# A change to a kernel

A Trainium2 kernel in raw Bass. Each change is traced through the code before it is run; then its result is given, and at the end why.

## The inputs

From the reference program:

~~~python
D_MODEL = 1024
BATCH = 1
SEQ = 256
DEPTH = 1
DEC_BATCH = 8
DEC_SEQ = 8
PAST_LEN = 2048
PAGE_SIZE = 128
SSD_D_INNER = D_MODEL
SSD_HEADDIM = 64
SSD_HEADS = SSD_D_INNER // SSD_HEADDIM
SSD_GROUPS = 2
SSD_STATE = 128
SSD_CONV = 4
SSD_CHUNK = 128
SSD_CONV_DIM = SSD_D_INNER + 2 * SSD_GROUPS * SSD_STATE
S5_WIDTH = D_MODEL
S5_GROUP = 16
S5_GROUPS = S5_WIDTH // S5_GROUP
S5_STATE = 64
IN_PROJ_SPLITS = (
    SSD_D_INNER,
    SSD_D_INNER + SSD_CONV_DIM,
    SSD_D_INNER + SSD_CONV_DIM + SSD_HEADS,
    SSD_D_INNER + SSD_CONV_DIM + SSD_HEADS + S5_WIDTH,
    SSD_D_INNER + SSD_CONV_DIM + SSD_HEADS + S5_WIDTH + D_MODEL,
)
IN_PROJ_DIM = SSD_D_INNER + SSD_CONV_DIM + SSD_HEADS + S5_WIDTH + 2 * D_MODEL
MEM_LEN = 256
MEM_HEADS = 4
MEM_HEAD_DIM = D_MODEL // MEM_HEADS
MOE_GROUPS = 4
MOE_EXPERTS_PER_GROUP = 8
MOE_TOP_K = 2
MOE_D_FF = D_MODEL // 2
NORM_EPS = 1e-6
kernel_name = 'hybrid_ssd_s5_memxattn_hmoe_step'
~~~

The reference program's inputs, by name, type and shape:

~~~text
x_prompt: float32 [1, 256, 1024]
x_sample: float32 [8, 8, 1024]
state_conv: float32 [1, 8, 3, 1536]
state_ssd: float32 [1, 8, 16, 64, 128]
state_s5_re: float32 [1, 8, 64, 64]
state_s5_im: float32 [1, 8, 64, 64]
cache_mem_k: float32 [1, 8, 256, 4, 256]
cache_mem_v: float32 [1, 8, 256, 4, 256]
mem_prompt: float32 [1, 256, 1024]
norm_mix_g: float32 [1, 1024]
w_in: float32 [1, 1024, 5648]
conv_w: float32 [1, 4, 1536]
conv_b: float32 [1, 1536]
ssd_dt_bias: float32 [1, 16]
ssd_a_log: float32 [1, 16]
ssd_d: float32 [1, 16]
ssd_norm_g: float32 [1, 1024]
w_ssd_branch: float32 [1, 1024, 1024]
s5_lambda_re: float32 [1, 64, 64]
s5_lambda_im: float32 [1, 64, 64]
s5_log_step: float32 [1, 64]
s5_b_re: float32 [1, 64, 64, 16]
s5_b_im: float32 [1, 64, 64, 16]
s5_c_re: float32 [1, 64, 16, 64]
s5_c_im: float32 [1, 64, 16, 64]
s5_d: float32 [1, 1024]
w_glu: float32 [1, 1024, 2048]
b_glu: float32 [1, 2048]
w_mix_out: float32 [1, 1024, 1024]
norm_mem_q_g: float32 [1, 1024]
norm_mem_kv_g: float32 [1, 1024]
w_mem_q: float32 [1, 1024, 1024]
w_mem_k: float32 [1, 1024, 1024]
w_mem_v: float32 [1, 1024, 1024]
w_mem_o: float32 [1, 1024, 1024]
norm_ffn_g: float32 [1, 1024]
w_router_group: float32 [1, 1024, 4]
b_router_group: float32 [1, 4]
w_router_expert: float32 [1, 1024, 32]
b_router_expert: float32 [1, 32]
w_exp_gate: float32 [1, 4, 8, 1024, 512]
w_exp_up: float32 [1, 4, 8, 1024, 512]
w_exp_down: float32 [1, 4, 8, 512, 1024]
norm_final_g: float32 [1024]
~~~

## The kernel

This version passes the check below. Parts that the changes do not touch are left out, as marked.

~~~python
from contextlib import ExitStack
import concourse.bass as bass
from concourse import mybir
F32 = mybir.dt.float32
F32R = mybir.dt.float32r
I32 = mybir.dt.int32
ACT = mybir.ActivationFunctionType
ALU = mybir.AluOpType
AX = mybir.AxisListType
P = 128
D = 1024
KT = D // P
NP, NS = 256, 64
T = NP + NS
NB, LS = 8, 8
ROWS = (128, 128, 64)
NC = 3
# ... lines 18 to 22 left out
NST = S5G * S5N // P
MEM, MH, MD = 256, 4, 256
# ... lines 25 to 29 left out
CH = 2048
RAW = 6
PAIR = 4
# ... lines 33 to 37 left out
RING = 6
STAT_SLOTS = 2
SPLIT_AT = 3 * 4096
Q = LS
NCK = T // Q
# ... lines 43 to 45 left out
V_MIX, V_SSD, V_Q, V_KV, V_FFN, V_D5, V_GLU, V_CW, V_CB = 0, 8, 16, 24, 32, 40, 48, 64, 112
BLOCKS = (
# ... lines 48 to 71 left out
    + [f"mv{m}" for m in range(4)]
)
LATE = {5: ["dtT"], 7: ["dt3"], 9: ["cs"]}
# ... lines 75 to 83 stand in the diff
    for m in range(CT):
        j += [f"xbc{m}"] + LATE.get(m, [])
    j += ["ye0", "yo0", "ye1", "yo1", "kk0", "kk1"]
    for ft in range(KT):
        j.append(f"fy{ft}")
# ... lines 89 to 109 left out
    j += [f"ga{m}" for m in range(4)] + ["ssy"]
    j += [f"ga{m}" for m in range(4, KT)] + [f"sb{m}" for m in range(KT)] + [f"gb{m}" for m in range(KT)]
    for h in range(2):
# ... lines 113 to 132 stand in the diff
    j += ["lg", "rk"]
    return j
PLAN = plan()
RB = 6
BANK = {job: (n % RB, n // RB) for n, job in enumerate(PLAN)}
assert len(BANK) == len(PLAN)
# ... lines 139 to 149 stand in the diff
def layer(nc, a, o):
    ctx = ExitStack()
    with ctx:
        def sb(name, shape, dt=F32):
            return ctx.enter_context(nc.sbuf_tensor(name, shape, dt))
        def sem(name):
            return ctx.enter_context(nc.semaphore(name))
        ring_at = (nc.sbuf_base + 31) // 32 * 32
        ring = sb("ring", [P, RING * 4096])
# ... lines 159 to 167 left out
        slots = [ring[:, 4096 * i:4096 * (i + 1)] for i in range(RING)]
        def w(at, *dims):
            n = 1
            for d in dims:
                n *= d
            v = work[:, at:at + n]
            return view(v, dims)
# ... lines 175 to 180 left out
        def view(v, dims):
            names = "abcd"[:len(dims)]
            if len(dims) == 1:
                return v
            kw = {names[i]: dims[i] for i in range(len(dims) - 1)}
            return v.rearrange(f"p ({' '.join(names)}) -> p {' '.join(names)}", **kw)
# ... lines 187 to 189 left out
        before = sb("before", [P, P])
# ... lines 191 to 211 left out
        ss = sb("ss", [P, 5])
# ... lines 213 to 220 left out
        psum = [ctx.enter_context(nc.psum_tensor(f"bank{i}", [P, 512], F32)) for i in range(8)]
# ... lines 222 to 226 left out
        def bank(job):
            return psum[BANK[job][0]]
        def got(eng, job):
            b, turn = BANK[job]
            eng.wait_ge(full[b], turn + 1)
        def done(eng, job):
            b, turn = BANK[job]
            eng.wait_ge(free[b], turn + 1)
        def emptied(ins, job):
            ins.then_inc(free[BANK[job][0]], 1)
# ... lines 237 to 241 left out
        def unit_of(name, half=0):
            return 2 * (BIDX[name] - SPLIT0) + half
        block = ctx.enter_context(nc.Block())
        xt = r(0, NC, D)
        hnT = w(0, KT, T)
        u5T = w(2560, Q, KT, NCK)
        kT = w(5120, KT, MEM)
        vm = w(7168, 2, D)
# ... lines 250 to 259 left out
        mnT = w(13056, KT, MEM)
# ... lines 261 to 266 left out
        memraw = view(ring[:, 21504:23552], (2, D))
# ... lines 268 to 275 left out
        bb = w(21760, 2, NST, S5K)
# ... lines 277 to 319 left out
        def op(at):
            return view(ops[at][:, :], (KT, T))
        hn_hi, hn_lo = op(18176), op(0)
        yb_hi, yb_lo = op(9216), op(13056)
        u5_hi, u5_lo = (view(ops[at][:, :], (Q, KT, NCK)) for at in (13056, 2560))
        mrg_hi, mrg_lo = op(0), op(15616)
        q_hi, q_lo = op(15360), op(0)
        ao_hi, ao_lo = op(0), op(15360)
# ... lines 328 to 340 stand in the diff
        pgT = w(3456, T)
        ysum = w(4608, D)
        tT = w(11008, KT, T)
        xhi, xlo = (view(xsplit[:, D * i:D * (i + 1)], (KT, P)) for i in range(2))
# ... lines 345 to 350 left out
        whi = [wsplit[:, 2 * CH * i:2 * CH * i + CH] for i in range(PAIR)]
        wlo = [wsplit[:, 2 * CH * i + CH:2 * CH * (i + 1)] for i in range(PAIR)]
# ... lines 353 to 361 left out
        def load_passes(eng):
            eng.wait_ge(s["npass"], 1)
            return eng.value_load(np_i[0:1, 0:1], min_val=1, max_val=NC)
        def squares(act, n0):
            for c in range(NC):
                R = ROWS[c]
                act.activation(hn2[0][0:R], h[0:R, c], ACT.Square, accum_out=ss[0:R, c:c + 1]).then_inc(s["ss"], 1)
                act.wait_ge(s["ss"], n0 + c + 1)
# ... lines 370 to 372 left out
        def _(sp):
            sp.dma_start(xt[:, 0:2, :], a["x_prompt"][0].rearrange("(c p) d -> p c d", p=P)).then_inc(s["ld_x"], 16)
            sp.dma_start(xt[0:NS, 2, :], a["x_sample"].rearrange("b l d -> (b l) d")).then_inc(s["ld_x"], 16)
            sp.dma_start(memraw, a["mem_prompt"][0].rearrange("(c p) d -> p c d", p=P)).then_inc(s["ld_mem"], 16)
            def load_block(n):
                name, weight, c0 = BLOCKS[n]
                m = n - STAT_SLOTS
                if m >= SPLIT0:
                    sp.wait_ge(s["wlo"], 2 * (m - SPLIT0) + 2)
                elif m >= 0:
                    got(sp, LAST[BLOCKS[m][0]])
                sp.dma_start(slots[n % STAT_SLOTS].rearrange("p (k n) -> p k n", k=KT), wblock(weight, c0)).then_inc(
# ... lines 385 to 390 stand in the diff
            load_block(1)
            for ri, name in enumerate(("state_s5_re", "state_s5_im")):
                small(st_nat[:, ri], a[name][0].rearrange("(r b) (s h) n -> (b s) r (h n)", r=2, h=2), "ld_s5")
            small(cv_nat[0:3 * NB], a["state_conv"][0].rearrange("b t n -> (b t) n"), "ld_s5")
            for ri, name in enumerate(("s5_c_re", "s5_c_im")):
                for h_ in range(2):
# ... lines 397 to 416 left out
            for t in range(KT):
# ... lines 418 to 422 left out
                if t >= 4:
                    sp.wait_ge(s[f"out_st{t % 4}"], 16 * (t // 4))
                sp.dma_start(hbuf[t % 4], a["state_ssd"][0].rearrange("b (t h) p n -> t (h p) b n", h=2)[t]).then_inc(
                    s[f"ld_st{t % 4}"], 16)
            for n in range(BIDX["ga1"], len(BLOCKS)):
                load_block(n)
                if BLOCKS[n][0] == "gb1":
# ... lines 430 to 448 stand in the diff
                sp.sem_inc(s[name], v)
            def load_chunk(g, skip, two, pos):
                x, part, half = CHUNKS[pos]
                slot, ex = pos % RAW, 2 * two + x
                if part < 2:
                    src = a[("w_exp_gate", "w_exp_up")[part]][0, skip:][bass.ds(g, 1), ex, 512 * half:512 * (half + 1)]
                else:
                    src = a["w_exp_down"][0, skip:][bass.ds(g, 1), ex, 256 * half:256 * (half + 1)]
                sp.dma_start(raw[slot].rearrange("p (k n) -> p k n", k=4 if part < 2 else 2),
                             src.rearrange("g (k p) f -> p (g k) f", p=P)).then_inc(raw_in[slot], 16)
# ... lines 459 to 467 left out
            npass = load_passes(sp)
# ... lines 469 to 473 left out
            sp.dma_start(gfin, a["norm_final_g"].rearrange("(a d) -> a d", a=1).to_broadcast([P, D])).then_inc(s["ld_fin"], 16)
        @block.gpsimd
        def _(pool):
            n = [0]
            def q(ins):
                n[0] += 1
                ins.then_inc(s["pool"], 1)
                pool.wait_ge(s["pool"], n[0])
# ... lines 482 to 553 left out
            pool.dma_start(o["ssdp"][0, 0].rearrange("(t h) p n -> (h p) t n", h=2), hlo).then_inc(s["out_hl"], 16)
# ... lines 555 to 564 left out
        def _(act):
            n = [0]
            def q(ins):
                n[0] += 1
                ins.then_inc(s["act"], 1)
                act.wait_ge(s["act"], n[0])
            def rows(dst, src, sem_):
                act.dma_start(dst, src).then_inc(s[sem_], 16)
# ... lines 573 to 582 left out
            def root(use, cols=slice(0, NC)):
                act.wait_ge(s["var"], use + 1)
                act.activation(rs0[:, cols], var[:, cols], ACT.Sqrt).then_inc(s["rs0"], 1)
            act.wait_ge(s["consts"], 1)
            act.wait_ge(s["ld_x"], 32)
            for c in range(NC):
                R = ROWS[c]
                act.activation(junk[0:R], xt[0:R, c], ACT.Square, accum_out=ss[0:R, c:c + 1]).then_inc(s["ss"], 1)
                act.wait_ge(s["ss"], c + 1)
            root(0)
            act.wait_ge(s["ld_mem"], 16)
            for c in range(2):
                act.activation(junk, memraw[:, c], ACT.Square, accum_out=ss[:, 3 + c:4 + c]).then_inc(s["ss"], 1)
                act.wait_ge(s["ss"], 4 + c)
            root(1, slice(NC, NC + 2))
            act.wait_ge(s["s5w"], 1)
            act.activation(s5p[:, 0], lam[:, 2 * NST:3 * NST], ACT.Exp).then_inc(s["s5c"], 1)
            act.wait_ge(s["s5w"], 2)
            act.activation(s5p[:, 3], s5p[:, 1], ACT.Exp).then_inc(s["s5c"], 1)
            act.activation(s5p[:, 0], s5p[:, 1], ACT.Exp, scale=float(Q))
            act.wait_ge(s["s5w"], 3)
            act.activation(e[:, 0, 1], s5p[:, 6], ACT.Sin)
            act.activation(e[:, 0, 0], s5p[:, 7], ACT.Sin).then_inc(s["s5c"], 1)
            for m in range(KT):
                got(act, f"u5{m}")
                emptied(act.activation(u5T[:, :, m], by_chunk(bank(f"u5{m}")[:, 0:T]), ACT.Copy), f"u5{m}")
            got(act, "s5h")
            emptied(act.activation(h0s.rearrange("p r b s -> p (r b s)"), bank("s5h")[:, 0:512], ACT.Copy), "s5h")
# ... lines 611 to 648 left out
            def conv_in(m):
# ... lines 650 to 653 left out
                dst = cvin[m % 2]
# ... lines 655 to 657 left out
            def conv_silu(m):
# ... lines 659 to 661 left out
                src = v[:, 256:344].rearrange("p (b l) -> p b l", b=NB)[:, :, 3:11]
# ... lines 663 to 751 left out
            def split_unit(u):
                if u < UNITS:
                    n = SPLIT0 + u // 2
                    act.wait_ge(w_in_sem[n % STAT_SLOTS], loads(n))
                    if u >= 2:
                        got(act, UNIT_LAST[u - 2])
                    act.activation(uhi[u % 2], unit_raw(u), ACT.Copy).then_inc(s["whi"], 1)
# ... lines 759 to 779 left out
            for m in range(KT):
# ... lines 781 to 785 left out
                if m == 6:
                    for k in range(KT):
                        act.wait_ge(s["yn"], k + 1)
                        act.activation(yb_hi[:, k], y[:, k], ACT.Copy).then_inc(s["yb_hi"], 1)
# ... lines 790 to 793 left out
            for m in range(KT):
# ... lines 795 to 798 left out
                if m == 2:
                    done(act, "fy7")
                    act.activation(u5_hi, u5T, ACT.Copy).then_inc(s["u5_hi"], 1)
            def merged_hi(m):
                act.wait_ge(s["glu_used"], m + 1)
                act.activation(mrg_hi[:, m], mrg[:, m], ACT.Copy).then_inc(s["mrg_hi"], 1)
            for m in range(KT):
                if m % 4 == 0:
                    if m:
                        act.wait_ge(s["glu_used"], m)
                    for k in range(m, m + 4):
# ... lines 810 to 812 left out
                        emptied(act.activation(by_chunk(val[:, k - m]), bank(f"gv{k}")[:, 0:T].rearrange("p (j c) -> p j c", j=Q), ACT.Identity,
                                               bias=vec[:, V_GLU + k:V_GLU + k + 1]), f"gv{k}")
# ... lines 815 to 817 left out
                if m >= 2:
                    act.wait_ge(s["glu_used"], m - 1)
# ... lines 820 to 823 left out
            for i in range(4):
                split_unit(unit_of("mx0") + i + 1)
            done(act, f"mx3{NC - 1}")
            squares(act, 5)
            root(2)
            for c in range(NC):
                for hf in range(2):
# ... lines 831 to 846 stand in the diff
                    if b >= 2 and i == 0:
# ... lines 848 to 883 stand in the diff
            squares(act, 8)
            root(3)
            def chunk_hi(pos, turn):
                act.wait_ge(raw_in[pos % RAW], turn)
                act.activation(whi[pos % PAIR], raw[pos % RAW], ACT.Copy).then_inc(s["hi"], 1)
            for pos in range(AHEAD):
                chunk_hi(pos, 16)
            act.wait_ge(s["rt_a"], 1)
            act.activation(rt[:, 2, :, 0:NG], rt[:, 1, :, 0:NG], ACT.Exp).then_inc(s["rt_e"], 1)
            act.wait_ge(s["rt_a"], 2)
            act.activation(rt[:, 12, :, 0:1], rt[:, 11, :, 0:1], ACT.Exp).then_inc(s["rt_e"], 1)
            npass = load_passes(act)
            with act.Fori(0, npass) as rr:
# ... lines 897 to 902 left out
                def slots_in(grp, g, skip):
                    act.wait_ge(s["gx_full"], grp * 3 + 3)
                    act.activation(pgT, psum[5][:, 0:T], ACT.Copy)
                    act.activation(cg[:, NE * skip:][:, bass.ds(g * NE, NE)], psum[5][:, T:T + NE], ACT.Copy).then_inc(s["gx_free"], 1)
                def group(g, last):
                    grp = rr * NG + g
                    base = grp * GCH
                    for two in range(NE // 2):
                        b2 = base + two * NCH
                        def silu(x):
                            act.wait_ge(s["chunk_done"], b2 + (2, 6)[x] + CD0)
                            act.activation(sil[x], psum[x][:, :], ACT.Silu).then_inc(s["sil"], 1)
                        def ht(x):
                            act.wait_ge(s["t_full"], grp * NE + 2 * two + x + 1)
                            act.activation(hthi[x].rearrange("p j n -> p (j n)"), psum[4][:, :], ACT.Copy).then_inc(s["hthi"], 1)
# ... lines 918 to 944 left out
        def _(pe):
            at = [0]
            def take(job):
                assert PLAN[at[0]] == job, (PLAN[at[0]], job)
                at[0] += 1
                b, turn = BANK[job]
                if turn:
                    pe.wait_ge(free[b], turn)
                return psum[b]
            def end(ins, job):
                ins.then_inc(full[BANK[job][0]], 1)
            def tr(out, in_, rows=P):
                return nc.tensor.transpose(out, in_, ident[0:rows, 0:rows])
# ... lines 958 to 979 left out
            pe.wait_ge(s["ld_par"], 16 * 13)
# ... lines 981 to 985 left out
            def norm_in(i, kind, c):
                R = ROWS[c] if kind == "x" else P
                pe.wait_ge(s["xn"], i + 1)
                for hf in range(2):
                    b = take(f"{kind}{c}{hf}")
                    for j in range(4):
                        ins = tr(b[:, P * j:P * j + R], xn[i % 2][0:R, P * (4 * hf + j):P * (4 * hf + j + 1)], R)
                    end(ins, f"{kind}{c}{hf}")
            for c in range(NC):
                norm_in(c, "x", c)
# ... lines 996 to 1002 stand in the diff
            pe.wait_ge(s["ld_s5"], 16 * 7)
            b = take("s5h")
            for ri in range(2):
                for k in range(2):
                    ins = tr(b[:, 256 * ri + P * k:256 * ri + P * (k + 1)], st_nat[:, ri, k])
# ... lines 1008 to 1021 left out
            def chunk_in(i):
# ... lines 1023 to 1028 left out
                for st in range(4 * i, 4 * i + 4):
                    for ri in range(2):
                        for h_ in range(2):
                            c0 = NCK * (4 * ri + st % 4)
# ... lines 1033 to 1165 left out
            for c in range(NC):
                R, c0 = ROWS[c], P * c
# ... lines 1168 to 1203 left out
            for i in range(4):
# ... lines 1205 to 1207 left out
                for t in (2 * i, 2 * i + 1):
                    b = take(f"yi{t}")
                    pe.wait_ge(s["mt"], 3 * i + 3)
                    for c in range(NC):
                        R, mt = ROWS[c], dm[i % 2][c]
                        for q_ in range(2):
                            hd = 2 * t + q_
# ... lines 1215 to 1241 left out
            def proj_split(kind, m, hi_, lo_, ready=None):
                job, u = f"{kind}{m}", unit_of(f"{kind}{m // 4}", m % 4 // 2)
                b = take(job)
                pe.wait_ge(s["wlo"], u + 1)
                for k in range(KT):
                    if ready:
                        pe.wait_ge(s[ready], k + 1)
                    wh, wl = (v[u % 2][:, k, P * (m % 2):P * (m % 2 + 1)] for v in (uhi, ulo))
                    nc.tensor.matmul(b[:, 0:T], wh, hi_[:, k], start=(k == 0), stop=False)
                    nc.tensor.matmul(b[:, 0:T], wh, lo_[:, k], start=False, stop=False)
                    ins = nc.tensor.matmul(b[:, 0:T], wl, hi_[:, k], start=False, stop=(k == KT - 1))
                end(ins, job)
# ... lines 1254 to 1273 left out
            pe.wait_ge(s["yb_lo"], KT)
# ... lines 1275 to 1278 left out
            pe.wait_ge(s["u5_lo"], 1)
# ... lines 1280 to 1283 left out
            pe.wait_ge(s["mrg_lo"], KT)
# ... lines 1285 to 1287 left out
            def norm_tr(kind, use):
                for c in range(NC):
                    R = ROWS[c]
                    pe.wait_ge(s["hn2"], 3 * use + c + 1)
                    for hf in range(2):
                        b = take(f"{kind}{c}{hf}")
                        src = hn2[c % 2] if kind == "hq" else tn[:, c]
                        for j in range(4):
                            ins = tr(b[:, P * j:P * j + R], src[0:R, P * (4 * hf + j):P * (4 * hf + j + 1)], R)
                        end(ins, f"{kind}{c}{hf}")
                done(pe, f"{kind}20")
# ... lines 1299 to 1337 stand in the diff
                        for m in range(2):
# ... lines 1339 to 1349 stand in the diff
                        ins = nc.tensor.matmul(psum[6][32 * hd:32 * hd + LS, 0:MEM], qT[:, 2 * hd + k, cols],
                                               kbT[bb % 2][:, 2 * hd + k], start=(k == 0), stop=(k == 1))
                ins.then_inc(s["sb_full"], 1)
            def sample_out(bb):
                b = take(f"ot{bb}")
                pe.wait_ge(s["osb"], bb + 1)
# ... lines 1356 to 1391 stand in the diff
            for c in range(NC):
                R = ROWS[c]
                for k in range(KT):
# ... lines 1395 to 1398 left out
            pe.wait_ge(s["rt_oh"], 1)
# ... lines 1400 to 1412 left out
            npass = load_passes(pe)
# ... lines 1414 to 1506 left out
        def _(dve):
            n = [0]
            def q(ins):
                n[0] += 1
                ins.then_inc(s["dve"], 1)
                dve.wait_ge(s["dve"], n[0])
            TT, TS, STT = dve.tensor_tensor, dve.tensor_scalar, dve.scalar_tensor_tensor
            def root(use, cols=slice(0, NC)):
                TS(var[:, cols], ss[:, cols], 1.0 / D, EPS, ALU.mult, ALU.add).then_inc(s["var"], 1)
                dve.wait_ge(s["var"], use + 1)
                dve.wait_ge(s["rs0"], use + 1)
                q(dve.reciprocal(rs0[:, cols], rs0[:, cols]))
                q(TT(rs1[:, cols], rs0[:, cols], rs0[:, cols], ALU.mult))
                q(TT(rs1[:, cols], rs1[:, cols], var[:, cols], ALU.mult))
                q(TS(rs1[:, cols], rs1[:, cols], -0.5, 1.5, ALU.mult, ALU.add))
                q(TT(rs[:, cols], rs0[:, cols], rs1[:, cols], ALU.mult))
            dve.wait_ge(s["consts"], 1)
            dve.wait_ge(s["ld_par"], 16 * 13)
# ... lines 1525 to 1528 left out
            dve.tensor_copy(vec[:, :], bank("par")[:, 0:124])
            emptied(dve.tensor_copy(lam[:, :], bank("par")[:, 128:232]), "par")
            done(dve, "par")
# ... lines 1532 to 1545 stand in the diff
                    emptied(TT(dst[:, 4 * hf:4 * hf + 4, P * c:P * c + R],
# ... lines 1547 to 1557 stand in the diff
            q(TT(xi, li, step, ALU.mult))
            TT(xr, lr, step, ALU.mult).then_inc(s["s5w"], 1)
            magic = 12582912.0
            q(TS(k_, xi, 1.0 / TWO_PI, magic, ALU.mult, ALU.add))
            q(TS(k_, k_, magic, None, ALU.subtract))
# ... lines 1563 to 1568 left out
            TS(redc, redc, PI, -PI, ALU.min, ALU.max).then_inc(s["s5w"], 1)
# ... lines 1570 to 1587 left out
            q(TS(t0, lbr, 1.0, None, ALU.subtract))
# ... lines 1589 to 1591 left out
            q(TT(cr, t1, den, ALU.mult))
            q(TT(t1, lbi, lr, ALU.mult))
# ... lines 1594 to 1599 stand in the diff
            TT(bb[:, 0], bnat[:, 0], crb, ALU.mult)
            TT(bb[:, 1], bnat[:, 1], crb, ALU.mult)
            TT(tm, bnat[:, 1], cib, ALU.mult)
# ... lines 1603 to 1608 stand in the diff
            dve.tensor_copy(lpow[:, 0, Q - 1], lbr)
            q(dve.tensor_copy(lpow[:, 1, Q - 1], lbi))
# ... lines 1611 to 1740 left out
            for c in range(NC):
                R = ROWS[c]
                for i in range(2):
                    job = f"tr{c}{i}"
                    got(dve, job)
                    src = bank(job)[0:R, :].rearrange("p (n d) -> p n d", n=8)
# ... lines 1747 to 1806 left out
            def split_unit(u):
                if u < UNITS:
                    dve.wait_ge(s["whi"], u + 1)
                    TT(ulo[u % 2], unit_raw(u), uhi[u % 2].bitcast(F32), ALU.subtract).then_inc(s["wlo"], 1)
            def low(part, high, whole, v, count):
                dve.wait_ge(s[part + "_hi"], count)
                TT(v(high[1]), v(whole), v(high[0]).bitcast(F32), ALU.subtract).then_inc(s[part + "_lo"], 1)
# ... lines 1814 to 1855 left out
            for m in range(KT):
# ... lines 1857 to 1865 left out
                STT(out=mrg[:, m], in0=v, scalar=0.5, in1=mrg[:, m], op0=ALU.mult, op1=ALU.add).then_inc(s["glu_used"], 1)
# ... lines 1867 to 1869 left out
            dve.wait_ge(s["ld_h"], 32)
# ... lines 1871 to 1877 left out
            def norm(kind, use, gain, dst):
                dve.wait_ge(s["ss"], 5 + 3 * use)
                root(use + 1)
                def scale(c):
# ... lines 1882 to 1884 left out
                    TS((hn2[c % 2] if kind == "hq" else tn[:, c])[0:R], h[0:R, c], rs[0:R, c:c + 1], None, ALU.mult).then_inc(
# ... lines 1886 to 1888 left out
                for c in range(NC):
                    R = ROWS[c]
                    for hf in range(2):
                        job = f"{kind}{c}{hf}"
                        got(dve, job)
                        emptied(TT(dst[:, 4 * hf:4 * hf + 4, P * c:P * c + R],
                                   bank(job)[:, :].rearrange("p (k l) -> p k l", k=4)[:, :, 0:R],
                                   vec[:, gain + 4 * hf:gain + 4 * hf + 4].unsqueeze(2).to_broadcast([P, 4, R]), ALU.mult), job)
                    if c == 0:
                        scale(2)
            norm("hq", 1, V_Q, hn2T)
# ... lines 1900 to 1935 stand in the diff
                    got(dve, job)
                    if b >= 2 and i == 0:
# ... lines 1938 to 1966 stand in the diff
                for c in range(NC):
                    R, job = ROWS[c], f"o{i}{c}"
# ... lines 1969 to 1973 left out
            def chunk_lo(pos, n):
                dve.wait_ge(s["hi"], n)
                TT(wlo[pos % PAIR], raw[pos % RAW], whi[pos % PAIR].bitcast(F32), ALU.subtract).then_inc(s["lo"], 1)
# ... lines 1977 to 1995 left out
            first_max(lgG, NG, 0, 4).then_inc(s["rt_oh"], 1)
            dve.wait_ge(s["rt_oh"], 1)
            oh = rt[:, 4, :, 0:NG]
            TT(rt[:, 1, :, 0:NG], lgG, wide(top(0), NG), ALU.subtract).then_inc(s["rt_a"], 1)
# ... lines 2000 to 2005 left out
            TT(top(11), top(14), top(9), ALU.subtract).then_inc(s["rt_a"], 1)
            dve.wait_ge(s["rt_e"], 1)
# ... lines 2008 to 2029 left out
            npass = load_passes(dve)
# ... lines 2031 to 2133 left out
~~~

## The check

Each version is built for the chip and then run in the instruction-level simulator with its race detector on. The run must end, and the outputs must be finite and agree with the reference within bounds. A version can fail by a data race, a semaphore race, a deadlock, NaN or inf, wrong values, a read of memory that it has not written, or a refusal by the build. The simulator fills memory that was never written with NaN and refuses most reads of bytes that still belong to an earlier tile. The race detector takes semaphore waits and drains, with what follows from them, as order. Queue order serves between TensorE's matmuls and transposes, except in the row-tile case below; on another engine it does not order a compute instruction's write after an earlier compute instruction's read, whatever the distance. It also counts as data races, when nothing orders them, two engines on one PSUM bank and 32-partition quadrant, reads included; two matmuls from different row tiles of one tiling mode into one bank and quadrant; and two Pool instructions in which different Q7 cores both read or both write the same 16 partitions, the cores being counted from each operand's start partition. A wait on an engine's compute instruction covers its earlier compute instructions. Most reads of SBUF or PSUM bytes last written under another tensor's name are refused, padding included.

## Change 1, to the kernel above

~~~diff
--- before.py
+++ after.py
@@ -75,9 +75,9 @@
 def plan():
     j = ["par"]
     j += [f"x{c}{h}" for c in range(NC) for h in range(2)]
-    j += [f"u5{m}" for m in range(2)]
+    j += [f"u5{m}" for m in range(4)]
     j += [f"m{c}{h}" for c in range(2) for h in range(2)]
-    j += [f"u5{m}" for m in range(2, KT)]
+    j += [f"u5{m}" for m in range(4, KT)]
     j += ["s5h", "cvs"]
     j += [f"ct{q}" for q in range(4)]
     j += STAGE
@@ -113,20 +113,18 @@
         j += [f"gv{m}" for m in range(4 * h, 4 * h + 4)] + [f"gg{m}" for m in range(4 * h, 4 * h + 4)]
     j += [f"mx{u}{c}" for u in range(4) for c in range(NC)]
     j += [f"hq{c}{h}" for c in range(NC) for h in range(2)]
-    j += [f"q{m}" for m in range(KT)]
-    j += ["sc00", "sc01"]
-    for k in range(2 * MH):
-        j.append("pt%d%d" % divmod(k, MH))
-        if k + 2 < 2 * MH:
-            j.append("sc%d%d" % divmod(k + 2, MH))
-        j.append("ao%d%d" % divmod(k, MH))
-    j += [f"kt0{i}" for i in range(4)]
-    for b in range(NB):
-        if b < NB - 1:
-            j += [f"kt{b + 1}{i}" for i in range(4)]
-        if b:
-            j.append(f"ot{b - 1}")
-        j.append(f"sp{b}")
+    j += [f"q{m}" for m in range(4)] + [f"kt0{i}" for i in range(4)] + [f"q{m}" for m in range(4, KT)]
+    j.append("sc0")
+    for k in range(NB):
+        if k < NB - 1:
+            j.append(f"sc{k + 1}")
+        j.append(f"pt{k}")
+        if k:
+            j.append(f"ot{k - 1}")
+        j.append(f"sp{k}")
+        if k < NB - 1:
+            j += [f"kt{k + 1}{i}" for i in range(4)]
+        j.append(f"ao{k}")
     j.append(f"ot{NB - 1}")
     j += [f"o{u}{c}" for u in range(4) for c in range(NC)]
     j += [f"ft{c}{h}" for c in range(NC) for h in range(2)]
@@ -139,11 +137,11 @@
 LAST = {f"{kind}{i}": f"{kind}{4 * i + 3}" for kind, n in (("u5", 2), ("xbc", 3), ("mk", 2), ("z", 1)) for i in range(n)}
 LAST.update({f"mv{i}": f"mv{2 * i + 1}" for i in range(2)})
 SEMS = (
-    "ld_par ld_x ld_mem ld_small ld_s5 ld_b ld_st0 ld_st1 ld_st2 ld_st3 ld_k0 ld_k1 ld_v0 ld_v1 ld_h ld_fin "
+    "ld_par ld_x ld_mem ld_small ld_s5 ld_b ld_st0 ld_st1 ld_st2 ld_st3 ld_k0 ld_k1 ld_k2 ld_v0 ld_v1 ld_v2 ld_h ld_fin "
     "dve act pool consts rows ss var rs0 xn s5w s5c s5par bmat btab rtab rot hprev sls ctab kbd xc convout "
     "u5_out u5_in "
     "zs dtx sp_e dt_ready cs_in wdec etot bblk csd csm mt y_done ysq yr yn glu_used "
-    "whi wlo hn_hi hn_lo yb_hi yb_lo u5_hi u5_lo mrg_hi mrg_lo q_hi q_lo ao_hi ao_lo hn2 nmax pexp sb_full ob_full osb zeroed rt_a rt_e rt_oh npass "
+    "whi wlo hn_hi hn_lo yb_hi yb_lo u5_hi u5_lo mrg_hi mrg_lo q_hi q_lo ao_hi ao_lo hn2 nmax prn nmax_s pexp_s sb_full ob_full osb zeroed rt_a rt_e rt_oh npass "
     "y_half loads pg gx_full gx_free xhi chunk_done hi lo sil hh t_full hthi htlo y_free sc_full sc_free rgdec fin fy "
     "out_v out_k out_s5 out_cv out_st0 out_st1 out_st2 out_st3 out_hl out_y0 out_y1 out_y2"
 ).split()
@@ -328,13 +326,15 @@
         hn2 = [w(17920 + D * i, D) for i in range(2)]
         hn2T = w(0, KT, T)
         qT = w(2560, KT, T)
-        kv = [w(9216, 2, 2, D), view(slots[5], (2, 2, D))]
-        kbT = [w(13312, KT, MEM), w(5120, KT, MEM)]
+        kv = [view(slots[5], (2, 2, D)), view(ring[:, 8192:12288], (2, 2, D)), w(9216, 2, 2, D)]
+        kbT = [w(13312, KT, MEM), w(0, KT, MEM)]
         aoT = w(15360, KT, T)
-        pr = [w(18944, MEM), w(17920, MEM)]
-        pT = [w(19200, 2, P), w(18176, 2, P)]
-        oS = w(19456, MEM)
-        att = w(19712, 2, 4)
+        pr = [w(17920 + 256 * i, MEM) for i in range(2)]
+        pT = [w(18432 + 256 * i, 2, P) for i in range(2)]
+        spr = [w(18944 + 256 * i, MEM) for i in range(2)]
+        spT = [w(19456 + 256 * i, 2, P) for i in range(2)]
+        oS = w(19968, MEM)
+        att, satt = w(20224, 2, 4), w(20232, 2, 4)
         tn = w(0, NC, D)
         tT = w(11008, KT, T)
         pg = w(3072, NC, P)
@@ -385,6 +385,15 @@
                     w_in_sem[n % STAT_SLOTS], 16)
             def small(dst, src, sem_):
                 sp.dma_start(dst, src).then_inc(s[sem_], 16)
+            def load_memory(b):
+                for i, (name, short) in enumerate((("cache_mem_k", "k"), ("cache_mem_v", "v"))):
+                    if b >= 3:
+                        if i == 0:
+                            got(sp, f"kt{b - 3}3")
+                        else:
+                            sp.wait_ge(s["ob_full"], b - 2)
+                    sp.dma_start(kv[b % 3][:, i], a[name][0, b].rearrange("(c p) h d -> p c (h d)", p=P)).then_inc(
+                        s[f"ld_{short}{b % 3}"], 16)
             load_block(0)
             for ri, name in enumerate(("s5_b_re", "s5_b_im")):
                 small(bnat[:, ri], a[name][0].rearrange("(s h) n k -> (h n) s k", h=2), "ld_b")
@@ -430,19 +439,15 @@
                     sp.wait_ge(s["yn"], KT)
                     sp.dma_start(h[:, 0:2, :], a["x_prompt"][0].rearrange("(c p) d -> p c d", p=P)).then_inc(s["ld_h"], 16)
                     sp.dma_start(h[0:NS, 2, :], a["x_sample"].rearrange("b l d -> (b l) d")).then_inc(s["ld_h"], 16)
-            sp.wait_ge(s["glu_used"], KT)
-            sp.wait_ge(s["out_hl"], 16)
-            for i in range(4):
-                sp.wait_ge(s[f"out_st{i}"], 32)
-            for b in range(NB):
-                for i, (name, short) in enumerate((("cache_mem_k", "k"), ("cache_mem_v", "v"))):
-                    if b >= 2:
-                        if i == 0:
-                            got(sp, f"kt{b - 2}3")
-                        else:
-                            sp.wait_ge(s["ob_full"], b - 1)
-                    sp.dma_start(kv[b % 2][:, i], a[name][0, b].rearrange("(c p) h d -> p c (h d)", p=P)).then_inc(
-                        s[f"ld_{short}{b % 2}"], 16)
+                    sp.wait_ge(s["out_hl"], 16)
+                    load_memory(0)
+                    sp.wait_ge(s["y_done"], KT)
+                    load_memory(1)
+                if BLOCKS[n][0] == "q0":
+                    sp.wait_ge(s["glu_used"], KT)
+                    load_memory(2)
+            for b in range(3, NB):
+                load_memory(b)
             sp.wait_ge(s["ob_full"], NB)
             for name, v in (("chunk_done", CD0), ("lo", LO0), ("hh", 2), ("hthi", 1), ("htlo", 1), ("gx_free", 1),
                             ("sc_free", 1)):
@@ -831,16 +836,6 @@
                     done(act, f"hq{c}{hf}")
                     v = (slice(None), slice(4 * hf, 4 * hf + 4), slice(P * c, P * c + ROWS[c]))
                     act.activation(q_hi[v], hn2T[v], ACT.Copy).then_inc(s["q_hi"], 1)
-            for m in range(KT):
-                if m % 2 == 0:
-                    split_unit(unit_of("q0") + m // 2 + 1)
-                got(act, f"q{m}")
-                emptied(act.activation(qT[:, m], bank(f"q{m}")[:, 0:T], ACT.Copy, scale=1.0 / 16), f"q{m}")
-            split_unit(unit_of("o0", 1))
-            def exps(k, scores):
-                act.wait_ge(s["nmax"], k + 1)
-                act.activation(pr[k % 2], scores[:, 0:MEM], ACT.Exp, bias=att[:, k % 2, 0:1],
-                               accum_out=att[:, k % 2, 1:2]).then_inc(s["pexp"], 1)
             def keys(b):
                 for i in range(2):
                     got(act, f"kt{b}{2 * i}")
@@ -848,36 +843,47 @@
                         act.wait_ge(s["sb_full"], b - 1)
                     emptied(act.activation(kbT[b % 2][:, 4 * i:4 * i + 2].rearrange("p k m -> p (k m)"),
                                            bank(f"kt{b}{2 * i}")[:, :], ACT.Copy), f"kt{b}{2 * i}")
-            exps(0, bank("sc00"))
-            for k in range(2 * MH):
-                c, hd = divmod(k, MH)
-                if k < 7:
-                    if k:
-                        got(act, "pt%d%d" % divmod(k - 1, MH))
-                    exps(k + 1, bank("sc%d%d" % divmod(k + 1, MH)))
-                got(act, f"pt{c}{hd}")
+            for m in range(KT):
+                if m % 2 == 0:
+                    split_unit(unit_of("q0") + m // 2 + 1)
+                if m == 4:
+                    keys(0)
+                got(act, f"q{m}")
+                emptied(act.activation(qT[:, m], bank(f"q{m}")[:, 0:T], ACT.Copy, scale=1.0 / 16), f"q{m}")
+            split_unit(unit_of("o0", 1))
+            def exps(k):
+                act.wait_ge(s["nmax"], k + 1)
+                emptied(act.activation(pr[k % 2], bank(f"sc{k}")[:, 0:MEM], ACT.Exp, bias=att[:, k % 2, 0:1],
+                                       accum_out=att[:, k % 2, 1:2]), f"sc{k}")
+            def sample_exps(b):
+                act.wait_ge(s["nmax_s"], b + 1)
+                act.activation(spr[b % 2], psum[6][:, 0:MEM], ACT.Exp, bias=satt[:, b % 2, 0:1],
+                               accum_out=satt[:, b % 2, 1:2]).then_inc(s["pexp_s"], 1)
+            def attended(c0, c1):
+                act.activation(ao_hi[:, :, c0:c1], aoT[:, :, c0:c1], ACT.Copy).then_inc(s["ao_hi"], 1)
+            exps(0)
+            sample_exps(0)
+            for k in range(NB):
+                got(act, f"pt{k}")
                 if k >= 2:
-                    got(act, "ao%d%d" % divmod(k - 2, MH))
-                emptied(act.activation(pT[k % 2].rearrange("p m l -> p (m l)"), bank(f"pt{c}{hd}")[:, 0:256], ACT.Copy),
-                        f"pt{c}{hd}")
-            keys(0)
-            exps(8, psum[6])
-            for b in range(NB):
-                if b < NB - 1:
-                    keys(b + 1)
-                got(act, f"sp{b}")
-                if b >= 2:
-                    act.wait_ge(s["ob_full"], b - 1)
+                    got(act, f"ao{k - 2}")
+                emptied(act.activation(pT[k % 2].rearrange("p m l -> p (m l)"), bank(f"pt{k}")[:, 0:256], ACT.Copy), f"pt{k}")
+                got(act, f"sp{k}")
+                if k >= 2:
+                    act.wait_ge(s["ob_full"], k - 1)
+                emptied(act.activation(spT[k % 2].rearrange("p m l -> p (m l)"), bank(f"sp{k}")[:, 0:256], ACT.Copy), f"sp{k}")
+                if k < NB - 1:
+                    exps(k + 1)
+                    keys(k + 1)
+                    sample_exps(k + 1)
                 else:
-                    got(act, f"ao1{2 + b}")
-                emptied(act.activation(pT[b % 2].rearrange("p m l -> p (m l)"), bank(f"sp{b}")[:, 0:256], ACT.Copy), f"sp{b}")
-                if b < NB - 1:
-                    exps(8 + b + 1, psum[6])
-                if b == 1:
-                    done(act, "ao13")
-                    act.activation(ao_hi[:, :, 0:NP], aoT[:, :, 0:NP], ACT.Copy).then_inc(s["ao_hi"], 1)
+                    act.wait_ge(s["sb_full"], NB)
+                    done(act, "ao3")
+                    attended(0, P)
+                    done(act, f"ao{NB - 1}")
+                    attended(P, NP)
             done(act, f"ot{NB - 1}")
-            act.activation(ao_hi[:, :, NP:T], aoT[:, :, NP:T], ACT.Copy).then_inc(s["ao_hi"], 1)
+            attended(NP, T)
             for i in range(1, 4):
                 split_unit(unit_of("o0") + i + 1)
             done(act, f"o3{NC - 1}")
@@ -996,7 +1002,7 @@
             done(pe, "x21")
             done(pe, "x20")
             for m in range(KT):
-                if m == 2:
+                if m == 4:
                     for c in range(2):
                         norm_in(NC + c, "m", c)
                 proj("u5", m, hnT, T)
@@ -1299,39 +1305,9 @@
                 done(pe, f"{kind}21")
             norm_tr("hq", 0)
             pe.wait_ge(s["q_lo"], 2 * NC)
-            for m in range(KT):
-                proj_split("q", m, q_hi, q_lo)
-            done(pe, "q7")
-            def scores(k):
-                c, hd = divmod(k, MH)
-                b = take(f"sc{c}{hd}")
-                for i in range(2):
-                    ins = nc.tensor.matmul(b[:, 0:MEM], qT[:, 2 * hd + i, P * c:P * (c + 1)], kT[:, 2 * hd + i],
-                                           start=(i == 0), stop=(i == 1))
-                end(ins, f"sc{c}{hd}")
-            scores(0)
-            scores(1)
-            for k in range(2 * MH):
-                c, hd = divmod(k, MH)
-                b = take(f"pt{c}{hd}")
-                done(pe, f"sc{c}{hd}")
-                for i in range(2):
-                    ins = tr(b[:, P * i:P * (i + 1)], pr[k % 2][:, P * i:P * (i + 1)])
-                end(ins, f"pt{c}{hd}")
-                if k + 2 < 2 * MH:
-                    scores(k + 2)
-                b = take(f"ao{c}{hd}")
-                done(pe, f"pt{c}{hd}")
-                for dt_i in range(2):
-                    for i in range(2):
-                        ins = nc.tensor.matmul(b[:, P * dt_i:P * (dt_i + 1)],
-                                               vm[:, i, MD * hd + P * dt_i:MD * hd + P * (dt_i + 1)], pT[k % 2][:, i],
-                                               start=(i == 0), stop=(i == 1))
-                end(ins, f"ao{c}{hd}")
-            pe.wait_ge(s["zeroed"], 1)
             def keys(bb):
-                K = kv[bb % 2][:, 0]
-                pe.wait_ge(s[f"ld_k{bb % 2}"], 16 * (bb // 2 + 1))
+                K = kv[bb % 3][:, 0]
+                pe.wait_ge(s[f"ld_k{bb % 3}"], 16 * (bb // 3 + 1))
                 for i in range(4):
                     b = take(f"kt{bb}{i}")
                     for k in range(2):
@@ -1339,11 +1315,23 @@
                             ft = 2 * i + k
                             ins = tr(b[:, 256 * k + P * m:256 * k + P * (m + 1)], K[:, m, P * ft:P * (ft + 1)])
                     end(ins, f"kt{bb}{i}")
+            for m in range(KT):
+                if m == 4:
+                    keys(0)
+                proj_split("q", m, q_hi, q_lo)
+            done(pe, "q7")
+            def scores(k):
+                c, hd = divmod(k, MH)
+                b = take(f"sc{k}")
+                for i in range(2):
+                    ins = nc.tensor.matmul(b[:, 0:MEM], qT[:, 2 * hd + i, P * c:P * (c + 1)], kT[:, 2 * hd + i],
+                                           start=(i == 0), stop=(i == 1))
+                end(ins, f"sc{k}")
             def sample_scores(bb):
                 for i in range(4):
                     done(pe, f"kt{bb}{i}")
                 if bb:
-                    pe.wait_ge(s["pexp"], 8 + bb)
+                    pe.wait_ge(s["pexp_s"], bb)
                 cols = slice(NP + LS * bb, NP + LS * (bb + 1))
                 for hd in range(MH):
                     for k in range(2):
@@ -1356,36 +1344,51 @@
                 for k in range(2):
                     ins = tr(b[:, P * k:P * (k + 1)], oS[:, P * k:P * (k + 1)])
                 end(ins, f"ot{bb}")
-            keys(0)
+            scores(0)
+            pe.wait_ge(s["zeroed"], 1)
             sample_scores(0)
-            for bb in range(NB):
-                V = kv[bb % 2][:, 1]
-                if bb < NB - 1:
-                    keys(bb + 1)
-                if bb:
-                    sample_out(bb - 1)
-                b = take(f"sp{bb}")
-                pe.wait_ge(s["pexp"], 8 + bb + 1)
-                for k in range(2):
-                    ins = tr(b[:, P * k:P * (k + 1)], pr[bb % 2][:, P * k:P * (k + 1)])
-                end(ins, f"sp{bb}")
-                if bb < NB - 1:
-                    sample_scores(bb + 1)
-                done(pe, f"sp{bb}")
-                pe.wait_ge(s[f"ld_v{bb % 2}"], 16 * (bb // 2 + 1))
-                if bb:
-                    pe.wait_ge(s["osb"], bb)
-                for hd in range(MH):
-                    for k in range(2):
-                        ins = nc.tensor.matmul(psum[7][32 * hd:32 * hd + LS, 0:MD], pT[bb % 2][:, k, 32 * hd:32 * hd + LS],
-                                               V[:, k, MD * hd:MD * (hd + 1)], start=(k == 0), stop=(k == 1))
+            for k in range(NB):
+                hd, V = k % MH, kv[k % 3][:, 1]
+                if k < NB - 1:
+                    scores(k + 1)
+                b = take(f"pt{k}")
+                pe.wait_ge(s["prn"], k + 1)
+                for i in range(2):
+                    ins = tr(b[:, P * i:P * (i + 1)], pr[k % 2][:, P * i:P * (i + 1)])
+                end(ins, f"pt{k}")
+                if k:
+                    sample_out(k - 1)
+                b = take(f"sp{k}")
+                pe.wait_ge(s["pexp_s"], k + 1)
+                for i in range(2):
+                    ins = tr(b[:, P * i:P * (i + 1)], spr[k % 2][:, P * i:P * (i + 1)])
+                end(ins, f"sp{k}")
+                if k < NB - 1:
+                    keys(k + 1)
+                b = take(f"ao{k}")
+                done(pe, f"pt{k}")
+                for dt_i in range(2):
+                    for i in range(2):
+                        ins = nc.tensor.matmul(b[:, P * dt_i:P * (dt_i + 1)],
+                                               vm[:, i, MD * hd + P * dt_i:MD * hd + P * (dt_i + 1)], pT[k % 2][:, i],
+                                               start=(i == 0), stop=(i == 1))
+                end(ins, f"ao{k}")
+                done(pe, f"sp{k}")
+                pe.wait_ge(s[f"ld_v{k % 3}"], 16 * (k // 3 + 1))
+                if k:
+                    pe.wait_ge(s["osb"], k)
+                for h_ in range(MH):
+                    for i in range(2):
+                        ins = nc.tensor.matmul(psum[7][32 * h_:32 * h_ + LS, 0:MD], spT[k % 2][:, i, 32 * h_:32 * h_ + LS],
+                                               V[:, i, MD * h_:MD * (h_ + 1)], start=(i == 0), stop=(i == 1))
                 ins.then_inc(s["ob_full"], 1)
+                if k < NB - 1:
+                    sample_scores(k + 1)
             sample_out(NB - 1)
-            done(pe, "ot7")
-            done(pe, "ao13")
-            pe.wait_ge(s["ao_lo"], 2)
             for i in range(4):
                 for c in range(NC):
+                    if i == 0:
+                        pe.wait_ge(s["ao_lo"], c + 1)
                     tok_split("o", i, c, ao_hi, ao_lo)
             norm_tr("ft", 1)
             b = take("lg")
@@ -1532,14 +1535,9 @@
             TS(hglu[:, :], vec[:, V_GLU + KT:V_GLU + 2 * KT], 0.5, None, ALU.mult).then_inc(s["s5w"], 1)
             dve.wait_ge(s["ss"], NC)
             root(0)
-            def norm_in(i, kind, c):
-                R = ROWS[c] if kind == "x" else P
-                src = xt[0:R, c] if kind == "x" else memraw[:, c]
-                if i >= 2:
-                    j = i - 2
-                    got(dve, f"x{j}1")
+            def scaled(i, src, R):
                 TS(xn[i % 2][0:R], src, rs[0:R, i:i + 1], None, ALU.mult).then_inc(s["xn"], 1)
-                dst, v0 = (hnT, V_MIX) if kind == "x" else (mnT, V_KV)
+            def turned(kind, c, R, dst, v0):
                 for hf in range(2):
                     job = f"{kind}{c}{hf}"
                     got(dve, job)
@@ -1547,11 +1545,11 @@
                                bank(job)[:, :].rearrange("p (k l) -> p k l", k=4)[:, :, 0:R],
                                vec[:, v0 + 4 * hf:v0 + 4 * hf + 4].unsqueeze(2).to_broadcast([P, 4, R]), ALU.mult), job)
             for c in range(NC):
-                norm_in(c, "x", c)
-            dve.wait_ge(s["ss"], NC + 2)
-            root(1, slice(NC, NC + 2))
-            for c in range(2):
-                norm_in(NC + c, "m", c)
+                R = ROWS[c]
+                if c == 2:
+                    got(dve, "x01")
+                scaled(c, xt[0:R, c], R)
+                turned("x", c, R, hnT, V_MIX)
             (step, xr, xi, mag, k_, t0, red, redc, lbr, lbi, cr, ci, den, t1, t2, t3) = (s5p[:, i] for i in range(16))
             lr, li = lam[:, 0:NST], lam[:, NST:2 * NST]
             dve.wait_ge(s["s5c"], 1)
@@ -1594,6 +1592,11 @@
             q(TT(t2, t0, li, ALU.mult))
             q(TT(t1, t1, t2, ALU.subtract))
             q(TT(ci, t1, den, ALU.mult))
+            dve.wait_ge(s["ss"], NC + 2)
+            root(1, slice(NC, NC + 2))
+            for c in range(2):
+                got(dve, f"x{c + 1}1")
+                scaled(NC + c, memraw[:, c], P)
             dve.wait_ge(s["ld_b"], 32)
             crb, cib = (v.unsqueeze(2).to_broadcast([P, NST, S5K]) for v in (cr, ci))
             tm, tm2 = w(15104, NST, S5K), w(15616, NST, S5K)
@@ -1603,6 +1606,8 @@
             q(TT(tm2, bnat[:, 0], cib, ALU.mult))
             TT(bb[:, 0], bb[:, 0], tm, ALU.subtract)
             q(TT(bb[:, 1], bb[:, 1], tm2, ALU.add))
+            for c in range(2):
+                turned("m", c, P, mnT, V_KV)
             ptmp = w(15104, 2, 4, NST)
             dve.memset(lpow[:, 0, Q], 1.0)
             dve.memset(lpow[:, 1, Q], 0.0)
@@ -1900,36 +1905,8 @@
             for c in range(NC):
                 for hf in range(2):
                     low("q", (q_hi, q_lo), hn2T, lambda x: x[:, 4 * hf:4 * hf + 4, P * c:P * c + ROWS[c]], 2 * c + hf + 1)
-            for i in range(4):
-                split_unit(unit_of("q0") + i + 1)
-            split_unit(unit_of("o0", 1))
-            def minus_max(k, src):
-                q(dve.reduce_max(att[:, k % 2, 3:4], src[:, 0:MEM], AX.X))
-                TS(att[:, k % 2, 0:1], att[:, k % 2, 3:4], -1.0, None, ALU.mult).then_inc(s["nmax"], 1)
-            def inverse(k):
-                dve.wait_ge(s["pexp"], k + 1)
-                q(dve.reciprocal(att[:, k % 2, 2:3], att[:, k % 2, 1:2]))
-                return att[:, k % 2, 2:3]
-            def head_out(k):
-                c, hd = divmod(k, MH)
-                got(dve, f"ao{c}{hd}")
-                emptied(dve.tensor_copy(aoT[:, 2 * hd:2 * hd + 2, P * c:P * (c + 1)],
-                                        bank(f"ao{c}{hd}")[:, 0:256].rearrange("p (k l) -> p k l", k=2)), f"ao{c}{hd}")
             dve.memset(psum[6][:, :], 0.0)
             dve.memset(psum[7][:, :], 0.0).then_inc(s["zeroed"], 1)
-            got(dve, "sc00")
-            minus_max(0, bank("sc00"))
-            for k in range(2 * MH):
-                c, hd = divmod(k, MH)
-                if k < 7:
-                    job = "sc%d%d" % divmod(k + 1, MH)
-                    got(dve, job)
-                    minus_max(k + 1, bank(job))
-                inv = inverse(k)
-                emptied(TS(pr[k % 2], pr[k % 2], inv, None, ALU.mult), f"sc{c}{hd}")
-                if k:
-                    head_out(k - 1)
-            head_out(7)
             def keys(b):
                 for i in range(2):
                     job = f"kt{b}{2 * i + 1}"
@@ -1938,29 +1915,57 @@
                         dve.wait_ge(s["sb_full"], b - 1)
                     emptied(dve.tensor_copy(kbT[b % 2][:, 4 * i + 2:4 * i + 4].rearrange("p k m -> p (k m)"),
                                             bank(job)[:, :]), job)
+            for i in range(4):
+                split_unit(unit_of("q0") + i + 1)
+                if i == 1:
+                    keys(0)
+            split_unit(unit_of("o0", 1))
+            def minus_max(v, src, name):
+                q(dve.reduce_max(v[:, 3:4], src[:, 0:MEM], AX.X))
+                TS(v[:, 0:1], v[:, 3:4], -1.0, None, ALU.mult).then_inc(s[name], 1)
+            def normalized(k):
+                v = att[:, k % 2]
+                done(dve, f"sc{k}")
+                q(dve.reciprocal(v[:, 2:3], v[:, 1:2]))
+                TS(pr[k % 2], pr[k % 2], v[:, 2:3], None, ALU.mult).then_inc(s["prn"], 1)
+            def head_out(k):
+                c, hd = divmod(k, MH)
+                got(dve, f"ao{k}")
+                emptied(dve.tensor_copy(aoT[:, 2 * hd:2 * hd + 2, P * c:P * (c + 1)],
+                                        bank(f"ao{k}")[:, 0:256].rearrange("p (k l) -> p k l", k=2)), f"ao{k}")
             def sample_out(b):
                 got(dve, f"ot{b}")
                 emptied(dve.tensor_copy(
                     aoT[:, :, NP + LS * b:NP + LS * (b + 1)].rearrange("p (h k) l -> p k h l", k=2),
                     bank(f"ot{b}")[:, 0:256].rearrange("p (k h l) -> p k h l", k=2, h=MH)[:, :, :, 0:LS]), f"ot{b}")
-            keys(0)
-            dve.wait_ge(s["sb_full"], 1)
-            minus_max(8, psum[6])
-            for b in range(NB):
-                if b < NB - 1:
-                    keys(b + 1)
-                if b:
-                    sample_out(b - 1)
-                inv = inverse(8 + b)
-                if b < NB - 1:
-                    dve.wait_ge(s["sb_full"], b + 2)
-                    minus_max(8 + b + 1, psum[6])
-                dve.wait_ge(s["ob_full"], b + 1)
-                TS(oS, psum[7][:, 0:MD], inv, None, ALU.mult).then_inc(s["osb"], 1)
-                if b == 2:
-                    low("ao", (ao_hi, ao_lo), aoT, lambda x: x[:, :, 0:NP], 1)
+            def sample_max(b):
+                dve.wait_ge(s["sb_full"], b + 1)
+                minus_max(satt[:, b % 2], psum[6], "nmax_s")
+            got(dve, "sc0")
+            minus_max(att[:, 0], bank("sc0"), "nmax")
+            sample_max(0)
+            for k in range(NB):
+                normalized(k)
+                if k < NB - 1:
+                    got(dve, f"sc{k + 1}")
+                    minus_max(att[:, (k + 1) % 2], bank(f"sc{k + 1}"), "nmax")
+                if k:
+                    sample_out(k - 1)
+                if k < NB - 1:
+                    keys(k + 1)
+                head_out(k)
+                v = satt[:, k % 2]
+                dve.wait_ge(s["pexp_s"], k + 1)
+                q(dve.reciprocal(v[:, 2:3], v[:, 1:2]))
+                dve.wait_ge(s["ob_full"], k + 1)
+                TS(oS, psum[7][:, 0:MD], v[:, 2:3], None, ALU.mult).then_inc(s["osb"], 1)
+                if k < NB - 1:
+                    sample_max(k + 1)
+                else:
+                    low("ao", (ao_hi, ao_lo), aoT, lambda x: x[:, :, 0:P], 1)
+                    low("ao", (ao_hi, ao_lo), aoT, lambda x: x[:, :, P:NP], 2)
             sample_out(NB - 1)
-            low("ao", (ao_hi, ao_lo), aoT, lambda x: x[:, :, NP:T], 2)
+            low("ao", (ao_hi, ao_lo), aoT, lambda x: x[:, :, NP:T], 3)
             for i in range(4):
                 if i:
                     split_unit(unit_of("o0") + i + 1)
~~~

### Trace

1. Hunks in diff order.
 - `plan()` moves the `m` jobs after `u53`. It renames the attention jobs `sc/pt/ao` to 0..7, keeps `ot/sp` 0..7, and merges the prompt and sample loops.
 - `SEMS` adds `ld_k2 ld_v2 prn nmax_s pexp_s` and drops `pexp`.
 - Buffers: three `kv` (slot 5, ring 8192:12288, work 9216), `kbT[1]` at work 0, and new `pr pT spr spT oS att satt`.
 - SP: `load_memory`, with loads moved into the block loop. Waits on `out_st0..3` >= 32 are removed.
 - ACT: `keys(0)` inside the q loop, `exps`, `sample_exps`, `attended`.
 - PE: `norm_in` for the memory rows at `m == 4`, then the merged loop.
 - DVE: `norm_in` is split into `scaled` and `turned`. `root(1, ...)` and `scaled(NC + c, ...)` move behind the `ci` computation, and `turned("m", ...)` behind the `bb` work. The attention part is rewritten. No hunk touches ACT between the first `Square` loop and the u5 copies.

2. Plan and PE order for the start. The plan now reads x00..x21, u50..u53, m00..m11, u54..u57. PE calls `norm_in(NC + c, "m", c)` at `m == 4`, after four `proj` calls, so `take` meets the expected names. This place is consistent.

3. `xn` reuse. Row set 3 goes to `xn[1]`, last read by the x1 transposes, and row set 4 to `xn[0]`, last read by x2. The new lines are `got(dve, f"x{c + 1}1")`: c=0 gives x11 and c=1 gives x21. For x itself, `if c == 2: got(dve, "x01")` guards `xn[0]`. Both guards equal the old `x{i-2}1` rule.

4. Moved `root(1)` on DVE. Question: who depends on its increments? DVE's `root` has `TS(var...).then_inc(s["var"], 1)`, then waits `rs0 >= use + 1`. `root(0)` takes `var` to 1. In the new text the next increment, to 2, is in `root(1, slice(NC, NC + 2))`, placed after `q(TT(ci, t1, den, ALU.mult))`.

5. Waits that DVE meets before that point. Straight after the x loop and the unpacking of `s5p` stands the unchanged `dve.wait_ge(s["s5c"], 1)`. In the old text `root(1)` stood above this line; now it stands below it.

6. Producer of `s5c`. ACT's printed stream is: `root(0)`, `act.wait_ge(s["ld_mem"], 16)`, two `Square` activations, `root(1, slice(NC, NC + 2))`, `act.wait_ge(s["s5w"], 1)`, then `act.activation(s5p[:, 0], lam[...], ACT.Exp).then_inc(s["s5c"], 1)`. ACT's `root` begins with `act.wait_ge(s["var"], use + 1)`, here `var >= 2`.

7. Running the values. After the x rows: `ss` = 3, `var` = 1, `rs0` = 1. ACT raises `ss` to 5 through the memory squares, then stands at `var >= 2`. DVE finishes the three `turned("x", ...)` calls, which need only PE, and stands at `s5c >= 1`. ACT cannot reach the Exp, because each engine follows its own instruction stream and the wait is ahead of it. DVE cannot reach the `TS` that makes `var` 2. `s5w` does not matter here: it is tested only after ACT's `root(1)`.

8. Could another increment open the cycle? For `s5c`, every printed increment is on ACT after `root(1)`. Lines 573 to 582 are left out, but they precede the definition of ACT's `root`. The first `s5c` count marks the Exp whose result DVE consumes, and the numbered handshake with `s5w` fits the passing version. For `var`, the printed increments come from DVE's `root`, and its uses are numbered from 0 in order. An extra hidden increment would shift every use. In the old order the chain was `var` 2 by DVE, `rs0` 2 by ACT, then `s5w` and `s5c`, with no cycle. In the new order the cycle is closed on every schedule.

9. Effect on the others. PE passes u50..u53, then `pe.wait_ge(s["xn"], i + 1)` with i = 3 needs `xn` = 4, which DVE never gives. ACT's u5 copies lie after its stuck point, so nothing frees those banks either. Nothing outside the pair unblocks it.

10. Later places, briefly. `kbT[1]` at work 0:2048 overlaps `q_lo`. Its first write waits for `kt1x`, issued by PE after `q7`, and completion of a PE increment covers the earlier matmuls. `ao_hi`, also at 0, is written after `act.wait_ge(s["sb_full"], NB)`, so the last read of `kbT[1]` is over. `satt` ends at 20232 + 8 = 20240, below `bb` at 21760 in the same work tensor.

11. Psum 6: `sample_scores(k + 1)` waits `pexp_s >= k + 1`, and ACT's exponential itself follows DVE's maximum through `nmax_s`. `normalized(k)` uses `done(dve, f"sc{k}")`, which ACT's `exps` raises. Both chains are ordered.

12. The removed `out_st` waits at 32 might leave stores reading `hbuf` while a `kv` load overwrites it. The placement of `hbuf` is in left-out lines, so this remains open. It would come much later than step 7.

13. Weighing. The circular wait between DVE (`s5c >= 1` before raising `var` to 2) and ACT (`var >= 2` before raising `s5c` to 1) is certain and falls in the opening phase. The open `out_st` question ranks behind it, since execution would never get there. The forecast is a run that stops in deadlock.

Verdict before the run: it deadlocks (chance of passing: 3 in 100).

### Result

The version deadlocked.

~~~text
DeadlockException: Deadlock detected!
simulate(): machine quiescent with 29 timeline(s) still parked — deadlock:
  core 0 I-2596: parked on SemWait { wait: SyncWait { sync_type: semaphore, id: 126, ant_name: Some("xn"), wait_mode: sem_ge_imm, wait_value: Some(4), wait_reg: None }, receive_overhead_ns: 12 }
  core 0 I-849: parked on SemWait { wait: SyncWait { sync_type: semaphore, id: 129, ant_name: Some("s5par"), wait_mode: sem_ge_imm, wait_value: Some(1), wait_reg: None }, receive_overhead_ns: 8 }
  core 0 I-8619: parked on SemWait { wait: SyncWait { sync_type: semaphore, id: 128, ant_name: Some("s5c"), wait_mode: sem_ge_imm, wait_value: Some(1), wait_reg: None }, receive_overhead_ns: 7 }
[cut]
~~~

## Trying a fix

Step 7 of the trace found this cycle. I-8619, parked on `s5c` >= 1, is the DVE wait it names; I-2596, on `xn` >= 4, is PE's row set 3. `s5par` at I-849 likely lies downstream. ACT's `root(1)` must follow its third `s5c` increment.

~~~diff
--- before.py
+++ after.py
@@ -600,5 +600,4 @@
                 act.activation(junk, memraw[:, c], ACT.Square, accum_out=ss[:, 3 + c:4 + c]).then_inc(s["ss"], 1)
                 act.wait_ge(s["ss"], 4 + c)
-            root(1, slice(NC, NC + 2))
             act.wait_ge(s["s5w"], 1)
             act.activation(s5p[:, 0], lam[:, 2 * NST:3 * NST], ACT.Exp).then_inc(s["s5c"], 1)
@@ -609,4 +608,5 @@
             act.activation(e[:, 0, 1], s5p[:, 6], ACT.Sin)
             act.activation(e[:, 0, 0], s5p[:, 7], ACT.Sin).then_inc(s["s5c"], 1)
+            root(1, slice(NC, NC + 2))
             for m in range(KT):
                 got(act, f"u5{m}")
~~~

ACT now serves all three `s5w` requests before `var` >= 2, so DVE can reach its later `root(1)`; the u5 copies still follow, and DVE needs none of them before that. No count or buffer changes. The main risk is a fault hidden so far in the attention part, above all `kv` loads over `hbuf` or other left-out buffers after the removed `out_st` waits. Chance of passing: 72 in 100.

The patched version passed the check.

The run confirms that the patched version ends, without a race and with right values, on this schedule of waits; it was not run on a chip. The patch cures the fault and adds no order beyond need: DVE raises `var` to 2 only behind `ci`. Nothing of the change is given up. The cause's "must follow its third `s5c` increment" leans on left-out DVE lines; the printed ones force it only past the first. The forecast's risk over `hbuf` also rested on left-out lines.

## Why change 1 failed

What decides the case is that each engine has its own instruction stream and synchronizes only through semaphores, as the code shows and the Trainium skill's overview page states. Before the change, both `root(1)` calls stood ahead of the first `s5c` exchange, so the two engines met the handshakes in one order. A chip would hang too (not run); the debugging-hangs page names unsatisfiable semaphore waits as a cause.

The trace in hindsight. The forecast was right, by the real cause; steps 5 to 7 decided it. Step 9's `xn` = 4 appears in the message. Recounted: guards x11 and x21, `ss` 3 then 5, and `satt` ending at 20240 all hold. Step 8 leaned on an inference about unseen increments; the message bears out `s5c` stuck below 1. Step 12 rested on the unprinted place of `hbuf`. The patched version keeps the removal of the `out_st` waits, so the check finds no race there; whether the regions overlap, and what would then order them, cannot be told without the place of `hbuf`.

To carry over. When a two-engine handshake is moved later on one engine, list the waits it now stands behind and check that each of them can be met, directly or through other engines, before the partner has passed its own half of the handshake.
